# A change to a kernel

A Trainium2 kernel in Tile. Each change is traced through the code before it is run; then its result is given, and at the end why.

## The inputs

From the reference program:

~~~python
D_MODEL = 1024
BATCH = 1
SEQ = 256
DEPTH = 2
N_A_LAYERS = DEPTH // 2
N_B_LAYERS = DEPTH - N_A_LAYERS
S5_GROUP = 16
S5_GROUPS = D_MODEL // S5_GROUP
S5_STATE = 64
DT_MIN = 1e-3
DT_MAX = 1e-1
N_HEADS = 16
HEAD_DIM = D_MODEL // N_HEADS
Q_BLOCK = 128
N_EXPERT_GROUPS = 4
EXPERTS_PER_GROUP = 8
N_EXPERTS = N_EXPERT_GROUPS * EXPERTS_PER_GROUP
TOP_K = 2
D_EXPERT = D_MODEL // 4
EPS = 1e-6
NEG = -1e30
kernel_name = "yoco_s5_fox_hier_moe_adaln"
~~~

The reference program's inputs, by name, type and shape:

~~~text
x: float32 [1, 256, 1024]
c: float32 [1, 1024]
ln_g: float32 [2, 2, 1024]
ada_w: float32 [2, 2, 1024, 3072]
ada_b: float32 [2, 2, 3072]
s5_w_in: float32 [1, 1024, 1024]
s5_lambda_re: float32 [1, 64, 64]
s5_lambda_im: float32 [1, 64, 64]
s5_log_dt: float32 [1, 64]
s5_b_re: float32 [1, 64, 64, 16]
s5_b_im: float32 [1, 64, 64, 16]
s5_c_re: float32 [1, 64, 16, 64]
s5_c_im: float32 [1, 64, 16, 64]
s5_d: float32 [1, 1024]
s5_w_out: float32 [1, 1024, 2048]
kv_g: float32 [1024]
kv_ada_w: float32 [1024, 2048]
kv_ada_b: float32 [2048]
kv_w: float32 [1024, 2064]
kv_fb: float32 [16]
k_norm_g: float32 [64]
fox_w_qg: float32 [1, 1024, 2048]
fox_q_norm_g: float32 [1, 64]
fox_w_o: float32 [1, 1024, 1024]
moe_wg: float32 [2, 1024, 4]
moe_bg: float32 [2, 4]
moe_we: float32 [2, 1024, 32]
moe_be: float32 [2, 32]
moe_w1: float32 [2, 32, 1024, 256]
moe_w3: float32 [2, 32, 1024, 256]
moe_w2: float32 [2, 32, 256, 1024]
~~~

## The kernel

This version passes the check below. Parts that the changes do not touch are left out, as marked.

~~~python
import math
from contextlib import ExitStack
from types import SimpleNamespace
import concourse.bass as bass
import concourse.tile as tile
from concourse import mybir
from concourse._compat import with_exitstack
from concourse.masks import make_identity
F32 = mybir.dt.float32
F32R = mybir.dt.float32r
BF = mybir.dt.bfloat16
I32 = mybir.dt.int32
AF = mybir.ActivationFunctionType
OP = mybir.AluOpType
AX = mybir.AxisListType.X
PSUM = bass.MemoryType.PSUM
D = 1024
T = 256
KD = 8
NE = 32
CAP = 32
NQ = NE // 4
EPS = 1e-6
BIG = 1e30
MAGIC = 12582912.0
LN2_HI = 0.693145751953125
LN2_LO = 1.4286067653e-06
C_C, C_LNG, C_KVG, C_ADAB, C_FB = 0, 8, 40, 48, 136
C_KG, C_QG = 137, 138
C_RB, C_LRE, C_LIM, C_LDT, C_GB, C_S5D, C_N = 140, 212, 244, 276, 308, 340, 356
@with_exitstack
def trunk(ctx: ExitStack, tc: tile.TileContext, A, out, ring=10, ring2=4, ring3=5, ring4=3, ring5=4, lpb=2, TK=2):
    nc = tc.nc
    V, S, G, PE = nc.vector, nc.scalar, nc.gpsimd, nc.tensor
    ENGINES = {e.engine for e in (V, S, G, PE)}
    const = ctx.enter_context(tc.tile_pool(name="const", bufs=1))
    small = ctx.enter_context(tc.tile_pool(name="small", bufs=2))
    wpool = ctx.enter_context(tc.tile_pool(name="ring", bufs=ring))
    slots = [wpool] * ring
    turn_ = [0]
    psum = ctx.enter_context(tc.tile_pool(name="psum", bufs=1, space=PSUM))
    def acc_tile():
        return psum.tile([128, 512], F32, tag="acc", name="acc", bufs=4)
    def mm_tile():
        return psum.tile([128, 512], F32, tag="mm", name="mm", bufs=4)
    ahead, later = [], []
    def new_slot():
        turn_[0] = (turn_[0] + 1) % len(slots)
        return slots[turn_[0]].tile([128, 2048], F32, tag="w", name="w")
    def fetch(src):
        t = new_slot()
        nc.sync.dma_start(t, src)
        return t
    def block(name, *idx):
        for i, (b, t) in enumerate(ahead):
            if b == (name, idx):
                del ahead[i]
                return t
        if (name, idx) in later:
            later.remove((name, idx))
        return fetch(A[name][idx])
    def prefetch(name, *idx):
        ahead.append(((name, idx), fetch(A[name][idx])))
    def set_slots(*pools):
        at = sorted(((j + 0.5) / n, i) for i, (_, n) in enumerate(pools) for j in range(n))
        slots[:] = [pools[i][0] for _, i in at]
    def grow(es, name, n, side="left"):
        pool = es.enter_context(tc.tile_pool(name=name, bufs=n, side=side))
        extra.append((pool, n))
        set_slots((wpool, ring), *extra)
    extra = []
    def shrink():
        extra.clear()
        set_slots((wpool, ring))
    cols = const.tile([128, C_N], F32, name="cols")
    nc.scalar.dma_start(cols, A["cols"])
    h = const.tile([128, 2, D], F32, name="h")
    nc.scalar.dma_start(h, A["x"].rearrange("(i p) d -> p i d", p=128))
    smallw = const.tile([128, KD, 88], F32, name="smallw")
    ident = const.tile([128, 128], F32, name="ident")
    make_identity(nc, ident)
    tri = const.tile([128, 128], F32, name="tri")
    trib = const.tile([128, 128], BF, name="trib")
    onesb = const.tile([128, 128], BF, name="onesb")
    V.memset(onesb, 1.0)
    ones = const.tile([128, 128], F32, name="ones")
    V.memset(ones, 1.0)
    slot = const.tile([128, CAP], F32, name="slot")
    G.iota(slot, pattern=[[1, CAP]], base=1, channel_multiplier=0, allow_small_or_imprecise_dtypes=True)
    desc = const.tile([128, NE], F32, name="desc")
    G.iota(desc, pattern=[[-1, NE]], base=NE, channel_multiplier=0, allow_small_or_imprecise_dtypes=True)
    nhalf = const.tile([128, 16], F32, name="nhalf")
    V.memset(nhalf, -0.5)
    hpi = const.tile([128, 1], F32, name="hpi")
    V.memset(hpi, math.pi / 2)
    sc = const.tile([128, KD], F32, name="sc")
    S.activation(sc, cols[:, C_C:C_C + KD], AF.Silu)
    sc32 = const.tile([128, KD, 32], F32, name="sc32")
    V.tensor_copy(sc32, sc[:, :, None].to_broadcast([128, KD, 32]))
    diag = const.tile([128, 32], F32, name="diag")
    for q in range(4):
        r = slice(32 * q, 32 * q + 32)
        G.tensor_copy(diag[r, :], ident[r, r])
    def bands(w):
        return w.rearrange("p (k q i) -> p q k i", q=4, i=32)
    def as_columns(ps, n, dst, bias):
        t = small.tile([128, 512], F32, tag="rows", name="bandsum", bufs=1)
        v = t[:, 0:32 * n].rearrange("p (k i) -> p k i", i=32)
        V.tensor_tensor(v, ps[:, 0:32 * n].rearrange("p (k i) -> p k i", i=32),
                        diag[:, None, :].to_broadcast([128, n, 32]), op=OP.mult)
        V.tensor_reduce(dst, v, axis=AX, op=OP.add)
        V.tensor_tensor(dst, dst, bias, op=OP.add)
    def ada_cols(name, bias, lng, sh, g):
        ps = mm_tile()
        for k in range(KD):
            w = bands(block(name, k))
            for q in range(4):
                PE.matmul(ps[32 * q:32 * q + 32, :], sc32[:, k, :], w[:, q], start=k == 0, stop=k == KD - 1)
            if k < KD - 1:
                yield
        m = small.tile([128, 16], F32, tag="mod", name="mod")
        as_columns(ps, 16, m, cols[:, bias:bias + 16])
        V.tensor_copy(sh, m[:, 0:8])
        V.scalar_tensor_tensor(g, m[:, 8:16], 1.0, cols[:, lng:lng + 8], op0=OP.add, op1=OP.mult)
        yield
    pick = const.tile([128, 2, 128], F32, name="pick")
# ... lines 127 to 129 left out
    def ada_cols_pe(name, j, put):
        ps = mm_tile()
        for b, w in enumerate([block(name, j, b) for b in range(4)]):
            for kk in range(2):
                for q in range(4):
                    PE.matmul(ps[32 * q:32 * q + 32, 0:256], sc32[:, 2 * b + kk, :],
                              bands(w[:, 1024 * kk:1024 * kk + 1024])[:, q],
                              start=b + kk == 0, stop=b == 3 and kk == 1)
        put(ps)
        yield
    def ada_gate_pe(name, j, li, gbc, at_once=False):
        ps = mm_tile() if at_once else acc_tile()
        rows = small.tile([128, 512], F32, tag="rows", name="rows", bufs=1)
        G.memset(rows, 0.0)
        for n in range(2):
            nc.scalar.dma_start(rows[32 * n:32 * n + 1, :], A["gbias"][li, n:n + 1, :])
        for b, w in enumerate([block(name, j, b) for b in range(4)]):
            for q in range(4):
                PE.matmul(ps[32 * q:32 * q + 32, :], sc32[:, 2 * b + q // 2, :], w[:, 512 * q:512 * q + 512],
                          start=b == 0, stop=b == 3)
            if not at_once:
                yield
        ins = V.tensor_tensor(rows, ps, rows, op=OP.add)
        if not at_once:
            tc.keep_in_program_order(ins)
        yield
        for n in range(2):
            pt = mm_tile()
            PE.matmul(pt, pick[:, n, :], rows, start=True, stop=True)
            S.activation(gbc[:, 512 * n:512 * n + 512], pt, AF.Copy)
    def silu_row(pool):
        o = pool.tile([128, D], F32, name="scr")
        for n in range(2):
            pt = mm_tile()
            for k in range(4):
                PE.matmul(pt[:, 128 * k:128 * k + 128], sc[:, 4 * n + k:4 * n + k + 1].to_broadcast([128, 128]), ident,
                          start=True, stop=True)
            S.activation(o[:, 512 * n:512 * n + 512], pt, AF.Copy)
        return o
    def ada_cols_v(name, j, sc_row, dst, bias, lng=None):
        for b in range(4):
            w = block(name, j, b)
            for c in range(2):
                wc = w[:, 1024 * c:1024 * c + 1024]
                V.tensor_tensor_reduce(wc, wc, sc_row, 1.0, 0.0, op0=OP.mult, op1=OP.add,
                                       accum_out=dst[:, 2 * b + c:2 * b + c + 1])
                yield
        V.tensor_tensor(dst, dst, cols[:, bias:bias + 8], op=OP.add)
        if lng is not None:
            V.scalar_tensor_tensor(dst, dst, 1.0, cols[:, lng:lng + 8], op0=OP.add, op1=OP.mult)
    def as_shift(bias, sh):
        return lambda ps: as_columns(ps, 8, sh, cols[:, bias:bias + 8])
    def as_gain(bias, lng, g):
        def put(ps):
            as_columns(ps, 8, g, cols[:, bias + 8:bias + 16])
            V.scalar_tensor_tensor(g, g, 1.0, cols[:, lng:lng + 8], op0=OP.add, op1=OP.mult)
        return put
    def run(g, n=99):
        for _ in range(n):
            if next(g, 0) == 0:
                return
    def mod_tiles(name):
        return (const.tile([128, KD], F32, name="sh" + name), const.tile([128, KD], F32, name="g" + name))
    def gate_tile(pool):
        return pool.tile([128, D], F32, tag="gbc", name="gbc", bufs=1)
    def new_ssq():
        return small.tile([128, 2, 2], F32, tag="ssq", name="ssq")
    def square(ssq, i, n):
        S.activation(mm_tile(), h[:, i, 512 * n:512 * n + 512], AF.Square, accum_out=ssq[:, i, n:n + 1])
    def rms(ssq, xs, i):
        ms = small.tile([128, 1], F32, tag="ms", name="ms")
        V.tensor_scalar(ms, ssq[:, i, 0:1], 1.0 / D, EPS, op0=OP.mult, op1=OP.add)
        V.scalar_tensor_tensor(ms, ssq[:, i, 1:2], 1.0 / D, ms, op0=OP.mult, op1=OP.add)
        rstd = small.tile([128, 1], F32, tag="rstd", name="rstd")
        G.tensor_tensor(rstd, ms, nhalf[:, 0:1], op=OP.pow)
        V.tensor_scalar(xs[:, i, :], h[:, i, :], rstd, None, op0=OP.mult)
    def across(xs, kk, pt):
        for k2 in range(2):
            k = 2 * kk + k2
            for i in range(2):
                PE.transpose(pt[:, 256 * k2 + 128 * i:256 * k2 + 128 * i + 128],
                             xs[:, i, 128 * k:128 * k + 128], ident)
        return pt
    def modulate(xs, sh, g, dst, done=None):
        for kk in range(4):
            pt = done[kk] if done else across(xs, kk, mm_tile())
            o = dst(kk)
            for k2 in range(2):
                k = 2 * kk + k2
                src = pt[:, 256 * k2:256 * k2 + 256]
                if k2 % 2:
                    V.tensor_scalar(o[:, k2, :], src, g[:, k:k + 1], sh[:, k:k + 1], op0=OP.mult, op1=OP.add)
                else:
                    S.activation(o[:, k2, :], src, AF.Identity, bias=sh[:, k:k + 1], scale=g[:, k:k + 1])
    def add(src, i, n):
        s = slice(512 * n, 512 * n + 512)
        V.tensor_tensor(h[:, i, s], src, h[:, i, s], op=OP.add)
    def add_gated(src, gbc, i, n, pool, tag="res", bufs=2):
        t = pool.tile([128, 512], F32, tag=tag, name=tag, bufs=bufs)
        V.tensor_tensor(t, src, gbc[:, 512 * n:512 * n + 512], op=OP.mult)
        add(t, i, n)
    def exp_parts(pool, x, shape, both=True):
        def t(n):
            return pool.tile(shape, F32, tag="ex" + n, name="ex" + n, bufs=1)
        n, f, p, e = t("n"), t("f"), t("p"), t("e")
        ei = pool.tile(shape, I32, tag="exi", name="exi", bufs=1)
        V.tensor_scalar(n, x, 1.0 / math.log(2.0), MAGIC, op0=OP.mult, op1=OP.add)
        V.tensor_scalar(n, n, -MAGIC, -126.0, op0=OP.add, op1=OP.max)
        V.tensor_scalar(n, n, 127.0, None, op0=OP.min)
# ... lines 239 to 244 left out
        V.tensor_scalar(e, n, 127.0, 8388608.0, op0=OP.add, op1=OP.mult)
        V.tensor_copy(ei, e)
        two = ei.bitcast(F32)
        V.tensor_tensor(p, p, two, op=OP.mult)
        return p, two
    def router(l, sh, g):
        sw = smallw[:, :, 16 + 36 * l:52 + 36 * l]
        c36 = small.tile([128, 36], F32, tag="c36", name="c36", bufs=1)
        t = small.tile([128, 512], F32, tag="rows", name="wsh", bufs=1)[:, :36 * KD].rearrange("p (k e) -> p k e", e=36)
        V.tensor_tensor(t, sw, sh[:, :, None].to_broadcast([128, KD, 36]), op=OP.mult)
        V.tensor_reduce(c36, t.rearrange("p k e -> p e k"), axis=AX, op=OP.add)
        pc = mm_tile()
        PE.matmul(pc[:, :36], ones, c36, start=True, stop=True)
        V.tensor_tensor(c36, pc[:, :36], cols[:, C_RB + 36 * l:C_RB + 36 * l + 36], op=OP.add)
        V.tensor_tensor(sw, sw, g[:, :, None].to_broadcast([128, KD, 36]), op=OP.mult)
        return c36
    orders = [[(n, (l, q, j)) for q in range(NQ) for n, m in (("wa", 8), ("wb", 4)) for j in range(m)]
              for l in range(2)]
    def load(l):
        while orders[l] and len(ahead) < len(slots) - 1:
            n, i = orders[l].pop(0)
            prefetch(n, *i)
    def moe(l, sh, g, gbc, c36, slots_):
        es = ExitStack()
        if slots_:
            grow(es, f"ring2{l}", slots_)
        ma = es.enter_context(tc.tile_pool(name=f"moe{l}", bufs=1))
        def rows_tile(n):
            return ma.tile([128, KD, 128], F32, tag="xg", name=n, bufs=3)
        hTs = [rows_tile("hT") for _ in range(2)]
        sw = smallw[:, :, 16 + 36 * l:52 + 36 * l]
        mb = []
        rstd = ma.tile([128, 2], F32, name="rstds")
        def across(i, n):
            pt = mm_tile()
            for k4 in range(4):
                k = 4 * n + k4
                PE.transpose(pt[:, 128 * k4:128 * k4 + 128], h[:, i, 128 * k:128 * k + 128], ident)
            o = hTs[i][:, 4 * n:4 * n + 4, :]
            src = pt.rearrange("p (k t) -> p k t", k=4)
            if i:
                V.tensor_copy(o, src)
            else:
                S.activation(o, src, AF.Copy)
        def norm(ssq):
            ms = small.tile([128, 2], F32, tag="ms2", name="ms2")
            V.tensor_scalar(ms, ssq[:, :, 0], 1.0 / D, EPS, op0=OP.mult, op1=OP.add)
            V.scalar_tensor_tensor(ms, ssq[:, :, 1], 1.0 / D, ms, op0=OP.mult, op1=OP.add)
            G.tensor_tensor(rstd, ms, nhalf[:, 0:2], op=OP.pow)
        def t2(n, w):
            return ma.tile([128, 2, w], F32, name=n)
# ... lines 296 to 299 left out
        selb = ma.tile([128, 2, NE], BF, name="selb")
        pls = []
        def logits(i, n):
            if not pls:
                pls.append(acc_tile())
            for k in range(4 * n, 4 * n + 4):
                PE.matmul(pls[0][:, 64 * i:64 * i + 36], hTs[i][:, k, :], sw[:, k],
                          start=k == 0 and i == 0, stop=k == KD - 1, skip_group_check=True)
        def route_tile(pl, i):
            V.scalar_tensor_tensor(lg[:, i], pl[:, 64 * i:64 * i + 36], rstd[:, i:i + 1], c36, op0=OP.mult, op1=OP.add)
            yield
            gl = lg[:, i, 0:4]
            def rank_first(x, w, mx):
                V.tensor_reduce(mx[:, i], x, axis=AX, op=OP.max)
                yield
                V.scalar_tensor_tensor(cand[:, i, 0:w], x, mx[:, i], desc[:, NE - w:], op0=OP.is_equal, op1=OP.mult)
                yield
                V.tensor_reduce(top[:, i], cand[:, i, 0:w], axis=AX, op=OP.max)
                yield
# ... lines 319 to 335 left out
        def weigh():
            V.tensor_tensor(ge, lg[:, :, 0:4], gm.to_broadcast([128, 2, 4]), op=OP.subtract)
            V.tensor_tensor(e2, m2, m1, op=OP.subtract)
            S.activation(ge, ge, AF.Exp)
            S.activation(e2, e2, AF.Exp)
            pr = mm_tile()
            PE.matmul(pr[:, 0:32], trib, selb[:, 0, :], start=True, stop=True)
            PE.matmul(pr[:, 32:64], onesb, selb[:, 0, :], start=True, stop=False)
            PE.matmul(pr[:, 32:64], trib, selb[:, 1, :], start=False, stop=True)
            PE.matmul(pr[:, 64:96], onesb, selb[:, 0, :], start=True, stop=False)
            PE.matmul(pr[:, 64:96], onesb, selb[:, 1, :], start=False, stop=True)
            V.scalar_tensor_tensor(rk.rearrange("p i e -> p (i e)"), pr[:, 0:64], 1.0,
                                   selb.rearrange("p i e -> p (i e)"), op0=OP.add, op1=OP.mult)
            most = ma.tile([128, 1], F32, name="most")
            mosti = ma.tile([128, 1], I32, name="mosti")
# ... lines 351 to 353 left out
        def gate_values():
            V.tensor_reduce(gs, ge, axis=AX, op=OP.add)
            V.scalar_tensor_tensor(r1, e2, 1.0, gs, op0=OP.add, op1=OP.mult)
            V.reciprocal(w1, r1)
            V.tensor_tensor(e2, e2, w1, op=OP.mult)
            for i in range(2):
                V.tensor_scalar(gates[:, i], o1[:, i], w1[:, i], None, op0=OP.mult)
                V.scalar_tensor_tensor(gates[:, i], o2[:, i], e2[:, i], gates[:, i], op0=OP.mult, op1=OP.add)
        scs, xgs, Ps, acc = {}, {}, {}, []
        shp = [128, 4, CAP]
        def place(q):
            P = mb[0].tile([128, 2, 4, CAP], F32, tag="P", name="P", bufs=2)
            Pr = mb[0].tile([128, 2, 4, CAP], F32, tag="Pr", name="Pr", bufs=1)
            e = slice(4 * q, 4 * q + 4)
            for i in range(2):
                V.tensor_tensor(P[:, i], slot[:, None, :].to_broadcast(shp), rk[:, i, e, None].to_broadcast(shp),
                                op=OP.is_equal)
                V.tensor_scalar(Pr[:, i], P[:, i], rstd[:, i:i + 1], None, op0=OP.mult)
            Ps[q] = P, Pr
        def gather(q):
            Pr = Ps[q][1]
            xg = xgs[q] = rows_tile("xg")
            for n in range(2):
                px = mm_tile()
                for c4 in range(4):
                    c = 4 * n + c4
                    for i in range(2):
                        PE.matmul(px[:, 128 * c4:128 * c4 + 128], h[:, i, 128 * c:128 * c + 128],
                                  Pr[:, i].rearrange("p a b -> p (a b)"), start=i == 0, stop=i == 1)
                for c4 in range(4):
                    c = 4 * n + c4
                    src = px[:, 128 * c4:128 * c4 + 128]
                    if c4 % 2:
                        V.tensor_scalar(xg[:, c], src, g[:, c:c + 1], sh[:, c:c + 1], op0=OP.mult, op1=OP.add)
                    else:
                        S.activation(xg[:, c], src, AF.Identity, bias=sh[:, c:c + 1], scale=g[:, c:c + 1])
        def spread(q):
            P = Ps.pop(q)[0]
            e = slice(4 * q, 4 * q + 4)
            pS = mm_tile()
            for i in range(2):
                V.tensor_tensor(P[:, i], P[:, i], gates[:, i, e, None].to_broadcast(shp), op=OP.mult)
                PE.transpose(pS[:, 128 * i:128 * i + 128], P[:, i].rearrange("p a b -> p (a b)"), ident)
            Sc = scs[q] = mb[0].tile([128, T], F32, tag="Sc", name="Sc", bufs=2)
            V.tensor_copy(Sc, pS[:, :T])
        def turned(a):
            pa = mm_tile()
            for f in range(2):
                PE.transpose(pa[:, 128 * f:128 * f + 128], a[:, 128 * f:128 * f + 128], ident)
            aT = mb[0].tile([128, 256], F32, tag="aT", name="aT", bufs=2)
            V.tensor_copy(aT, pa[:, 0:256])
            return aT
        def first(q, between):
            xg = xgs.pop(q)
            ph = mm_tile()
            for k in range(KD):
                w = block("wa", l, q, k)
                for s in range(4):
                    PE.matmul(ph[32 * s:32 * s + 32, :], xg[:, k, 32 * s:32 * s + 32],
                              w[:, 512 * s:512 * s + 512], start=k == 0, stop=k == KD - 1)
                if k in between:
                    between[k]()
            a = mb[0].tile([128, 256], F32, tag="a", name="a", bufs=2)
            S.activation(a, ph[:, 0:256], AF.Silu)
            V.tensor_tensor(a, a, ph[:, 256:512], op=OP.mult)
            return a
        def second(q, aT, y, n):
            py = mm_tile()
            for f in range(2):
                w = block("wb", l, q, 2 * n + f)
                for s in range(4):
                    PE.matmul(py[32 * s:32 * s + 32, :], aT[:, 128 * f + 32 * s:128 * f + 32 * s + 32],
                              w[:, 512 * s:512 * s + 512], start=f == 0, stop=f == 1)
            c = slice(512 * n, 512 * n + 512)
            V.tensor_tensor(y[:, c], py, gbc[:, c], op=OP.mult)
        def scatter(q, y, n, done=None):
            for i in range(2):
                PE.matmul(acc[i][n], scs[q][:, 128 * i:128 * i + 128], y[:, 512 * n:512 * n + 512],
                          start=q == 0, stop=q == NQ - 1, skip_group_check=True)
                if done:
                    done(i, n, acc[i][n])
        def overflow(rv):
            with tc.If(rv > CAP):
                gov = t2("gov", NE)
                V.tensor_scalar(gov, rk, float(CAP) + 0.5, None, op0=OP.is_gt)
                V.tensor_tensor(gov, gov, gates, op=OP.mult)
                hnT = [rows_tile("hnT") for _ in range(2)]
                for i in range(2):
                    x = mb[0].tile([128, D], F32, tag="y", name="xn", bufs=2)
                    V.tensor_scalar(x, h[:, i], rstd[:, i:i + 1], None, op0=OP.mult)
                    for kk in range(2):
                        pt = mm_tile()
                        for k4 in range(4):
                            k = 4 * kk + k4
                            o = pt[:, 128 * k4:128 * k4 + 128]
                            PE.transpose(o, x[:, 128 * k:128 * k + 128], ident)
                            V.tensor_scalar(hnT[i][:, k, :], o, g[:, k:k + 1], sh[:, k:k + 1],
                                            op0=OP.mult, op1=OP.add)
                with tc.For_i(0, NQ, 1) as q:
                    gcol = t2("gcol", 4)
                    nc.sync.dma_start(gcol, gov.rearrange("p i (q s) -> p i q s", s=4)[:, :, bass.ds(q, 1), :]
                                      .rearrange("p i o s -> p i (o s)"))
                    for s in range(4):
                        c = slice(512 * s, 512 * s + 512)
                        def part(name, j):
                            w = mb[0].tile([128, 2, 512], F32, tag="y", name="ow", bufs=2)
                            nc.sync.dma_start(w, A[name][l, bass.ds(q, 1), 2 * j:2 * j + 2, :, c]
                                              .rearrange("o k p n -> p (o k) n"))
                            return w
                        ph = [mm_tile() for _ in range(2)]
                        for kp in range(4):
                            w = part("wa", kp)
                            for i in range(2):
                                for kk in range(2):
                                    PE.matmul(ph[i], hnT[i][:, 2 * kp + kk, :], w[:, kk],
                                              start=kp + kk == 0, stop=kp == 3 and kk == 1)
                        aTs = []
                        for i in range(2):
                            a = mb[0].tile([128, 256], F32, tag="a", name="oa", bufs=2)
                            S.activation(a, ph[i][:, 0:256], AF.Silu)
                            V.scalar_tensor_tensor(a, a, gcol[:, i, s:s + 1], ph[i][:, 256:512],
                                                   op0=OP.mult, op1=OP.mult)
                            aTs.append(turned(a))
                        for n in range(2):
                            w = part("wb", n)
                            py = [mm_tile() for _ in range(2)]
                            for f in range(2):
                                for i in range(2):
                                    PE.matmul(py[i], aTs[i][:, 128 * f:128 * f + 128], w[:, f],
                                              start=f == 0, stop=f == 1)
                            for i in range(2):
                                add_gated(py[i], gbc, i, n, mb[0], "y", 2)
        def start(gated, ssq, fill, after):
            with tc.manual_schedule(engines=ENGINES):
                steps = [gated(i) for i in range(2)]
                for st in steps:
                    next(st)
                for i, st in enumerate(steps):
                    next(st)
                    across(i, 1)
                    square(ssq, i, 1)
                    logits(i, 1)
                after()
                mb.append(es.enter_context(tc.tile_pool(name=f"moeb{l}", bufs=1, side="right")))
                norm(ssq)
                step(fill, 4)
                for _ in zip(*[route_tile(pls[0], i) for i in range(2)]):
                    pass
                mosti = weigh()
                place(0)
                gather(0)
                gate_values()
            load(l)
            return mosti
        def experts(mosti, fill, done, tail=()):
            y = None
            for q in range(NQ):
                last = q == NQ - 1
                work = {}
                if last:
                    scatter(q - 1, y, 1)
                    overflow(nc.values_load(mosti[0:1, 0:1], min_val=0, max_val=T))
                elif q:
                    work[1] = lambda y=y: scatter(q - 1, y, 1)
                a = first(q, work)
                if q == 0:
                    step(fill, 99)
                    acc[:] = [[acc_tile() for _ in range(2)] for _ in range(2)]
                if not last:
                    place(q + 1)
                    gather(q + 1)
                spread(q)
                aT = turned(a)
                y = mb[0].tile([128, D], F32, tag="y", name="y", bufs=2)
                second(q, aT, y, 0)
                if last:
                    scatter(q, y, 0, done)
                second(q, aT, y, 1)
                if last:
                    scatter(q, y, 1, done)
                else:
# ... lines 535 to 547 left out
    def step(work, n=1):
        for _ in range(n):
            while work and next(work[0], 0) == 0:
                work.pop(0)
    t32 = [128, 32]
    uy = ExitStack()
    yp = uy.enter_context(tc.tile_pool(name="uy", bufs=1, side="right"))
    gb00 = gate_tile(yp)
    uT = yp.tile([128, 8, T], F32, name="uT")
    s5 = ExitStack()
    sp = s5.enter_context(tc.tile_pool(name="s5", bufs=1))
    hnT = sp.tile([128, KD, T], F32, name="hnT")
    braw = sp.tile([128, 2, 32, 32], F32, name="braw")
    craw = sp.tile([128, 2, 32, 32], F32, name="craw")
    hp = ExitStack()
    hpool = hp.enter_context(tc.tile_pool(name="hn0", bufs=1))
# ... lines 564 to 567 left out
    jmp = hpool.tile([128, 128], F32, name="jmp")
    G.iota(jmp, pattern=[[1, 128]], base=0, channel_multiplier=-1, allow_small_or_imprecise_dtypes=True)
    def st(n):
        return sp.tile(t32, F32, name=n)
# ... lines 572 to 574 left out
    def turn(x):
        V.tensor_scalar(rnd, x, MAGIC, -MAGIC, op0=OP.add, op1=OP.add)
        V.tensor_tensor(x, x, rnd, op=OP.subtract)
    TWO_PI = 2 * math.pi * (1 - 1e-7)
    p, two = exp_parts(sp, ldt, t32)
    V.tensor_tensor(dt, p, two, op=OP.add)
    V.tensor_tensor(th, lim, dt, op=OP.mult)
    V.tensor_scalar(th, th, 1.0 / (2 * math.pi), None, op0=OP.mult)
    turn(th)
    V.tensor_scalar(th2, th, 2.0, None, op0=OP.mult)
    turn(th2)
    V.tensor_scalar(tE, th, 128.0, None, op0=OP.mult)
    turn(tE)
    cosT = sp.tile([128, 32, 64], F32, name="cosT")
    sinT = sp.tile([128, 32, 64], F32, name="sinT")
    tix = sp.tile([128, 64], F32, name="tix")
# ... lines 591 to 598 left out
    V.tensor_tensor(z, lre, dt, op=OP.mult)
    p, two = exp_parts(sp, z, t32)
    V.tensor_tensor(mag, p, two, op=OP.add)
    V.scalar_tensor_tensor(em1, two, -1.0, p, op0=OP.add, op1=OP.add)
    V.tensor_tensor(mag2, mag, mag, op=OP.mult)
# ... lines 604 to 616 left out
    xs = hpool.tile([128, 2, D], F32, name="xs")
# ... lines 618 to 620 left out
    are, aim = st("are"), st("aim")
    kre = sp.tile([128, 2, 32], F32, name="kre")
    kim = sp.tile([128, 2, 32], F32, name="kim")
    Ere, Eim = st("Ere"), st("Eim")
    V.tensor_tensor(hs, hs, hs, op=OP.mult)
    V.tensor_tensor(hE, hE, hE, op=OP.mult)
    V.tensor_scalar(am1, hs, -2.0, 1.0, op0=OP.mult, op1=OP.add)
    V.tensor_tensor(are, am1, mag, op=OP.mult)
    V.tensor_tensor(am1, am1, em1, op=OP.mult)
    V.scalar_tensor_tensor(am1, hs, -2.0, am1, op0=OP.mult, op1=OP.add)
    V.tensor_tensor(aim, mag, sin1, op=OP.mult)
    V.tensor_scalar(hE, hE, -2.0, 1.0, op0=OP.mult, op1=OP.add)
    V.tensor_tensor(Ere, hE, mag2, op=OP.mult)
    V.tensor_tensor(Eim, sE, mag2, op=OP.mult)
    V.tensor_tensor(den, lre, lre, op=OP.mult)
    V.tensor_tensor(tmp, lim, lim, op=OP.mult)
    V.tensor_tensor(den, den, tmp, op=OP.add)
    V.reciprocal(den, den)
    V.tensor_tensor(cre, am1, lre, op=OP.mult)
    V.tensor_tensor(tmp, aim, lim, op=OP.mult)
    V.tensor_tensor(cre, cre, tmp, op=OP.add)
    V.tensor_tensor(cre, cre, den, op=OP.mult)
    V.tensor_tensor(cim, aim, lre, op=OP.mult)
    V.tensor_tensor(tmp, am1, lim, op=OP.mult)
    V.tensor_tensor(cim, cim, tmp, op=OP.subtract)
    V.tensor_tensor(cim, cim, den, op=OP.mult)
# ... lines 647 to 652 left out
    half = sp.tile([128, 2], F32, name="half")
# ... lines 654 to 656 left out
    keep = sp.tile([128, 2, 64], F32, name="keep")
    V.memset(keep, 1.0)
    V.memset(keep[:, :, 0:1], 0.0)
    V.tensor_scalar(tri, jmp, 0.0, None, op0=OP.is_ge)
    V.tensor_scalar(trib, jmp, 0.0, None, op0=OP.is_gt)
# ... lines 662 to 668 left out
    modulate(xs, sh00, g00, lambda kk: hnT[:, 2 * kk:2 * kk + 2, :], turned_xs)
    def drive_u(m, ps):
        if m not in wu and m // 2 not in wu:
            wu[m // 2] = block("win", m // 2)
        w = wu[m // 2].rearrange("p (k c) -> p k c", k=8)
        for k in range(KD):
            for hh in range(2):
                for v in range(2):
                    c0 = 128 * (m % 2) + 64 * hh
                    PE.matmul(ps[64 * v:64 * v + 64, 128 * hh:128 * hh + 128], w[:, k, c0:c0 + 64], hnT[:, k, v::2],
                              start=k == 0 and hh == 0, stop=k == KD - 1, skip_group_check=True)
        S.activation(uT[:, m, :], ps[:, :T], AF.Copy)
# ... lines 681 to 683 left out
    lp = s5.enter_context(tc.tile_pool(name="s5loop", bufs=1))
# ... lines 685 to 691 left out
    kds = [sp.tile([128, 2, 2, 64], F32, name=f"kd{j}") for j in range(2)]
# ... lines 693 to 698 left out
    def prepare_b(m):
        p4 = slice(4 * m, 4 * m + 4)
        ab = lp.tile([128, 2, 2, 2, 2, 32], F32, tag="ab", name="ab", bufs=1)
        t1 = lp.tile([128, 2, 4, 32], F32, tag="abt", name="abt", bufs=1)
        t2 = lp.tile([128, 2, 4, 32], F32, tag="abu", name="abu", bufs=1)
# ... lines 704 to 707 left out
        def halves(x):
            return x.rearrange("p (h q) c -> p h (q c)", h=2)
        def at(ri, v):
            return ab[:, ri, :, v].rearrange("p h q c -> p h (q c)")
# ... lines 712 to 716 left out
    def flip_b(m):
        pt = mm_tile()
        ab = bzs[m]
        for hh in range(2):
            for ri in range(2):
                o = 256 * hh + 128 * ri
                PE.transpose(pt[:, o:o + 128], ab[:, ri, hh].rearrange("p v q c -> p (v q c)"), ident)
        bz = bzs[m] = lp.tile([128, 2, 2, 2, 128], F32, tag="bz", name="bz", bufs=1)
        for pr in range(2):
            S.activation(bz[:, pr].rearrange("p v r s -> p (v r s)"), pt, AF.Copy, scale=half[:, pr:pr + 1])
    def prepare_c(m):
        p4 = slice(4 * m, 4 * m + 4)
        cz = lp.tile([128, 3, 2, 4, 32], F32, tag="cz", name="cz", bufs=2)
        t1 = lp.tile([128, 2, 2, 4, 32], F32, tag="ct1", name="ct1", bufs=1)
        t2 = lp.tile([128, 2, 2, 4, 32], F32, tag="ct2", name="ct2", bufs=1)
# ... lines 732 to 746 left out
    def direct(m, pk):
        cz, _ = czs[m]
        for q in range(4):
            o = slice(32 * (q % 2), 32 * (q % 2) + 32)
            for ri in range(2):
                PE.matmul(pk[o, 32 * (q // 2):32 * (q // 2) + 32], braw[:, ri, 4 * m + q, :], cz[:, ri, 0, q, :],
                          start=ri == 0, stop=ri == 1)
    def direct_d(m, pk):
        kd = czs[m][1]
        for q in range(2):
            r = slice(32 * q, 32 * q + 32)
            V.tensor_tensor(kd[r, :, 0, r], pk[r, 0:64].rearrange("p (h c) -> p h c", h=2), kd[r, :, 0, r], op=OP.add)
    def drive(m):
        m1 = lp.tile([128, 2, 2, 4, 64], F32, tag="m1", name="m1", bufs=lpb)
        m2 = lp.tile([128, 2, 2, 4, 64], F32, tag="m2", name="m2", bufs=lpb)
# ... lines 762 to 776 left out
    def scan(m, hf):
        m1, m2 = ms_[m][:2]
        if not hf:
            rt = lp.tile([128, 2, 4, 64], F32, tag="rt", name="rt", bufs=1)
# ... lines 781 to 786 left out
        if not hf:
            p4 = slice(4 * m, 4 * m + 4)
            carry = lp.tile([128, 2, 4], F32, tag="carry", name="carry", bufs=2)
            c2 = lp.tile([128, 2, 4], F32, tag="c2", name="c2", bufs=2)
# ... lines 791 to 797 left out
    def turn_back(m):
        m1, m2, _ = ms_[m]
        p4 = slice(4 * m, 4 * m + 4)
        for dst, tab in ((m1, cosT), (m2, sinT)):
            V.tensor_tensor(dst.rearrange("p h r a j -> p (h r) a j"), m2.rearrange("p h r a j -> p (h r) a j"),
                            tab[:, None, p4, :].to_broadcast([128, 4, 4, 64]), op=OP.mult)
# ... lines 804 to 822 left out
    def value(m):
        if m % 2 == 0:
            wval[m // 2] = block("woutv", m // 2)
        for t in range(2):
            for n in range(2):
                c0 = 1024 * (m % 2) + 512 * n
                PE.matmul(val[t][n], uT[:, m, 128 * t:128 * t + 128], wval[m // 2][:, c0:c0 + 512],
                          start=m == 0, stop=m == 7)
# ... lines 831 to 859 left out
    M = moe(0, sh01, g01, gb01, router(0, sh01, g01), ring2)
    step(side, 99)
    gp = uy.enter_context(tc.tile_pool(name="gate", bufs=1, side="right"))
    vg = gp.tile([128, 2, D], F32, name="vg")
    uH, uL = (gp.tile([128, KD, T], F32R, name=n) for n in ("uH", "uL"))
# ... lines 865 to 868 left out
    def split_u(m):
        S.activation(uH[:, m], uT[:, m], AF.Copy)
        V.tensor_tensor(uL[:, m], uT[:, m], uH[:, m].bitcast(F32), op=OP.subtract)
    def split_w(w):
        o = gp.tile([128, 2, 512], F32R, tag="ws", name="ws", bufs=3)
        S.activation(o[:, 0], w, AF.Copy)
        V.tensor_tensor(o[:, 1], w, o[:, 0].bitcast(F32), op=OP.subtract)
        return o
    def gated(pg, i, n):
        sg = gp.tile([128, 512], F32, tag="sg", name="sg", bufs=2)
        S.activation(sg, pg, AF.Sigmoid)
        yield
        V.tensor_tensor(sg, sg, vg[:, i, 512 * n:512 * n + 512], op=OP.mult)
        add(sg, i, n)
        yield
# ... lines 884 to 910 left out
    def after():
        uy.close()
        grow(more, "ring3", ring3, "right")
    mosti = M.start(lambda i: gated(pg[i], i, 1), ssq, fill, after)
    ssq2 = new_ssq()
    def add_square(i, n, src):
        add(src, i, n)
        square(ssq2, i, n)
# ... lines 919 to 923 left out
    ap = es.enter_context(tc.tile_pool(name="heads", bufs=1))
    e2 = ExitStack()
    tp = e2.enter_context(tc.tile_pool(name="fox", bufs=1, side="right"))
    ev = ExitStack()
    vp = ev.enter_context(tc.tile_pool(name="values", bufs=1, side="right"))
# ... lines 929 to 934 left out
    VP = [9, 9, 4, 3]
# ... lines 936 to 940 left out
    def quarters(b):
        return (0, 2, 1, 3) if b == ("wo", 3) else range(4)
    def split_next():
# ... lines 944 to 953 left out
        o = tp.tile([128, 2, 512], F32R, tag="ws", name="ws", bufs=3)
# ... lines 955 to 957 left out
    def quarter():
        while len(ready) < 3 and (todo or rest_blocks or rest):
            split_next()
        turns[0] += 1
        if turns[0] % VP[turns[0] // 20 % 4] == 0:
            step(vwork)
        return ready.pop(0)
    between = []
    def tick(n=1):
        for _ in range(n):
            while between and next(between[0], 0) == 0:
                between.pop(0)
    def hn_parts(xs, sh, g, also=None):
        o = tp.tile([128, KD, 2, T], F32R, tag="hn", name="hn", bufs=1)
# ... lines 972 to 976 left out
        for kk in range(4):
            xf = tp.tile([128, 2, T], F32, tag="xf", name="xf", bufs=2)
# ... lines 979 to 991 left out
    xs = tp.tile([128, 2, D], F32, tag="xs", name="xs", bufs=1)
# ... lines 993 to 997 left out
    kn = ap.tile([128, 2, 16, 66], F32, name="kn")
    qn = ap.tile([128, 2, 16, 66], F32, name="qn")
    v = vp.tile([128, 2, D], F32, name="v")
    G.memset(kn[:, :, :, 65:66], 1.0)
    G.memset(qn[:, :, :, 64:65], 1.0)
    pz = acc_tile()
    def forget_logits(kk, x):
        for k2 in range(2):
            k = 2 * kk + k2
            PE.matmul(pz[:16, :T], smallw[:, k, 0:16], x[:, k2, :], start=k == 0, stop=k == KD - 1)
    hk = hn_parts(xs, shkv, gkv, forget_logits)
    def project(src, n, use):
        pk = [acc_tile() for _ in range(2)]
        for k in range(KD):
            w = quarter()
            for a, b in ((0, 0), (1, 0), (0, 1)):
                for i in range(2):
                    PE.matmul(pk[i], src[:, k, a, 128 * i:128 * i + 128], w[:, b],
                              start=k + a + b == 0, stop=k == KD - 1 and b == 1)
            tick()
        between.append(use(n, pk))
    gqk = tp.tile([128, 1], F32, name="gqk")
    V.tensor_tensor(gqk, cols[:, C_KG:C_KG + 1], cols[:, C_QG:C_QG + 1], op=OP.mult)
    V.tensor_scalar(gqk[0:64], gqk[0:64], 1.0 / 8, None, op0=OP.mult)
    def head_norm(dst):
        def use(n, pk):
            ss = [ap.tile([128, 8], F32, tag="ss", name="ss", bufs=2) for _ in range(2)]
            rs = [ap.tile([128, 8], F32, tag="rs", name="rs", bufs=2) for _ in range(2)]
            sqs = []
            for i in range(2):
                sq = tp.tile([128, 512], F32, tag="xf", name="sq", bufs=2)
# ... lines 1029 to 1042 left out
    def use_v(n, pk):
        for i in range(2):
            S.activation(v[:, i, 512 * n:512 * n + 512], pk[i], AF.Copy)
        yield
    def forget_gates():
        zT = ap.tile([16, T], F32, name="zT")
# ... lines 1049 to 1053 left out
        def a32(n):
            return ap.tile(t32, F32, name="f_" + n)
# ... lines 1056 to 1058 left out
        V.tensor_tensor(fa, fa, fz, op=OP.min)
# ... lines 1060 to 1062 left out
        V.tensor_tensor(fe, p, two, op=OP.add)
        V.tensor_scalar(fs, fe, 2.0, None, op0=OP.add)
        V.reciprocal(fs, fs)
        V.tensor_tensor(fs, fs, fe, op=OP.mult)
        V.tensor_tensor(f2, fs, fs, op=OP.mult)
# ... lines 1068 to 1071 left out
        V.scalar_tensor_tensor(fp, fp, 1.0, fs, op0=OP.add, op1=OP.mult)
        V.tensor_scalar(fz, fz, 0.0, None, op0=OP.min)
# ... lines 1074 to 1081 left out
    mask = vp.tile([128, 2, 128], F32, name="mask")
# ... lines 1083 to 1086 left out
    def turned_heads(hg):
        ts = hts[hg] = []
        for src, nm in ((kn, "kA"), (qn, "qA")):
            dst = ap.tile([66, 4, T], F32, tag=nm, name=nm, bufs=1)
# ... lines 1091 to 1104 left out
    def weights(hg):
        kA, qA = hts.pop(hg)
        prs = hps[hg] = []
        for qt in range(2):
            w = 128 * (qt + 1)
            pr = vp.tile([128, 4, w], F32, tag=f"pr{qt}", name="pr", bufs=1)
            prs.append(pr)
            mx = small.tile([128, 4], F32, tag="mx", name="mx")
            sm = small.tile([128, 4], F32, tag="sm", name="sm")
# ... lines 1114 to 1131 left out
    def turned_weights(hg):
# ... lines 1133 to 1136 left out
        pT = vp.tile([128, 4, 3, 128], F32, tag="pT", name="pT", bufs=2)
# ... lines 1138 to 1152 left out
    def ahead_of_moe():
        while todo:
            b = todo.pop(0)
            rest_blocks.append(b)
            prefetch(*b)
        while later:
            n, i = later.pop(0)
            prefetch(n, *i)
        while gate_blocks:
            prefetch(*gate_blocks.pop(0))
        load(1)
    def release():
        es.close()
        grow(er, "ring4", ring4)
        ahead_of_moe()
        return
        yield
    def both(*gs):
        gs = list(gs)
        while gs:
            for g in list(gs):
                if next(g, 0) == 0:
                    gs.remove(g)
                else:
                    yield
# ... lines 1178 to 1206 left out
        V.tensor_scalar(o, o, 1.0, 0.5, op0=OP.add, op1=OP.mult)
        V.tensor_tensor(o, po.rearrange("p (a t) -> p a t", a=2), o, op=OP.mult)
    def split_values(hg):
        o = sgT[:, 2 * hg:2 * hg + 2, :]
        hi, lo = oT[:, 2 * hg:2 * hg + 2, 0, :], oT[:, 2 * hg:2 * hg + 2, 1, :]
        S.activation(hi, o, AF.Copy)
        V.tensor_tensor(lo, o, hi.bitcast(F32), op=OP.subtract)
    def out_proj(hg):
        for c in quarters(("wo", hg)):
            w = quarter()
            m, n = 2 * hg + c // 2, c % 2
            for i in range(2):
                for a, b in ((0, 0), (1, 0), (0, 1)):
                    PE.matmul(wacc[i][n], oT[:, m, a, 128 * i:128 * i + 128], w[:, b],
                              start=m + a + b == 0, stop=m == 7 and b == 1)
            if hg < 3:
                tick(1 + c % 2)
# ... lines 1224 to 1233 left out
    sgT = tp.tile([128, 8, T], F32, tag="xs", name="sgT", bufs=1)
# ... lines 1235 to 1250 left out
    oT = tp.tile([128, KD, 2, T], F32R, tag="hn", name="oT", bufs=1)
# ... lines 1252 to 1271 left out
    M = moe(1, sh11, g11, gb11, c36, 0)
# ... lines 1273 to 1277 left out
    def added(i):
        yield
        add(wacc[i][1], i, 1)
        yield
    mosti = M.start(added, ssq, fill, lambda: None)
    def add_out(i, n, src):
        add(src, i, n)
        c = slice(512 * n, 512 * n + 512)
        nc.sync.dma_start(out[0, 128 * i:128 * i + 128, c], h[:, i, c])
    M.experts(mosti, fill, add_out)
    er.close()
def layouts(x, c, ln_g, ada_w, ada_b, s5_w_in, s5_lambda_re, s5_lambda_im, s5_log_dt, s5_b_re, s5_b_im,
# ... lines 1290 to 1293 left out
    def col(a):
        return np.asarray(a).reshape(-1, 128).T
# ... lines 1296 to 1305 left out
    cols[:, C_S5D:C_S5D + 16] = np.tile(np.asarray(s5_d[0]).reshape(16, 64).T, (2, 1))
# ... lines 1307 to 1310 left out
    def pairs(a):
        return np.asarray(a).reshape(32, 2, 64).transpose(1, 2, 0).reshape(128, 32)
# ... lines 1313 to 1327 left out
    def by_state(re, im):
        o = np.zeros((2, 64, 2, 32, 2, 16), f)
        for ri, a in enumerate((re, im)):
            a = np.asarray(a).reshape(32, 2, 64, 16)
            for s in range(2):
                o[s, :, ri, :, s] = a[:, s].transpose(1, 0, 2)
        return o.reshape(128, 2, 32, 32)
    s5b = by_state(s5_b_re[0], s5_b_im[0])
    s5c = by_state(np.asarray(s5_c_re[0]).transpose(0, 2, 1), np.asarray(s5_c_im[0]).transpose(0, 2, 1))
    def rows(w, per):
        k, n = w.shape
        return w.reshape(k // 128 // per, per, 128, n).transpose(0, 2, 1, 3).reshape(-1, 128, per * n)
    def chunks(w):
        n = w.shape[1] // 512
        return w.reshape(2, 4, 128, n, 512).transpose(3, 0, 2, 1, 4).reshape(n, 2, 128, 2048)
    def bands(w):
        n = w.shape[1] // 256
        return w.reshape(8, 128, n, 256).transpose(2, 1, 0, 3).reshape(n, 128, 2048)
    d = {"x": np.asarray(x)[0], "cols": cols, "smallw": smallw, "s5b": s5b, "s5c": s5c}
    def over(w):
        return w.T.reshape(4, 2, 128, D).transpose(0, 2, 1, 3).reshape(4, 128, 2 * D)
    def sets(w, turned=()):
        return np.stack([over(w[:, D * j:D * j + D]) if j in turned else rows(w[:, D * j:D * j + D], 2)
                         for j in range(w.shape[1] // D)])
# ... lines 1352 to 1362 left out
    w13 = np.concatenate([np.asarray(moe_w1), np.asarray(moe_w3)], axis=-1)
    d["wa"] = w13.reshape(2, NQ, 4, KD, 128, 512).transpose(0, 1, 3, 4, 2, 5).reshape(2, NQ, KD, 128, 2048)
    d["wb"] = (np.asarray(moe_w2).reshape(2, NQ, 4, 2, 128, 2, 512).transpose(0, 1, 5, 3, 4, 2, 6)
               .reshape(2, NQ, 4, 128, 2048))
    return {n: np.ascontiguousarray(a) for n, a in d.items()}
def kernel(**inputs):
    import concourse.bacc as bacc
    from concourse.bass_utils import run_bass_kernel_spmd
    arrays = layouts(**inputs)
    nc = bacc.Bacc("TRN2", target_bir_lowering=False, num_devices=1)
    A = {n: nc.dram_tensor(n, a.shape, mybir.dt.from_np(a.dtype), kind="ExternalInput").ap()
         for n, a in arrays.items()}
    out = nc.dram_tensor("out_0_dram", (1, T, D), F32, kind="ExternalOutput").ap()
    with tile.TileContext(nc, schedule_with_timeline_sim=True) as tc:
        trunk(tc, A, out)
    r = run_bass_kernel_spmd(nc, [arrays], core_ids=[0])
    return r.results[0]["out_0_dram"]
~~~

## The check

Each version is built for the chip and then run in the instruction-level simulator with its race detector on. The run must end, and the outputs must be finite and agree with the reference within bounds. A version can fail by a data race, a semaphore race, a deadlock, NaN or inf, wrong values, a read of memory that it has not written, or a refusal by the build. The simulator fills memory that was never written with NaN and refuses most reads of bytes that still belong to an earlier tile. Tile gives a tile its slot at its first write; tiles of one tag take their slots in the order in which the code first writes them, while other ready work may be reordered; a deadlock over slots is found when the kernel is built.

## Change 1, to the kernel above

~~~diff
--- before.py
+++ after.py
@@ -29,7 +29,7 @@
 C_KG, C_QG = 137, 138
 C_RB, C_LRE, C_LIM, C_LDT, C_GB, C_S5D, C_N = 140, 212, 244, 276, 308, 340, 356
 @with_exitstack
-def trunk(ctx: ExitStack, tc: tile.TileContext, A, out, ring=10, ring2=4, ring3=5, ring4=3, ring5=4, lpb=2, TK=2):
+def trunk(ctx: ExitStack, tc: tile.TileContext, A, out, ring=12, ring2=4, ring3=5, ring4=3, ring5=4, lpb=2, TK=2):
     nc = tc.nc
     V, S, G, PE = nc.vector, nc.scalar, nc.gpsimd, nc.tensor
     ENGINES = {e.engine for e in (V, S, G, PE)}
@@ -95,8 +95,8 @@
     V.memset(hpi, math.pi / 2)
     sc = const.tile([128, KD], F32, name="sc")
     S.activation(sc, cols[:, C_C:C_C + KD], AF.Silu)
-    sc32 = const.tile([128, KD, 32], F32, name="sc32")
-    V.tensor_copy(sc32, sc[:, :, None].to_broadcast([128, KD, 32]))
+    def sc32(k):
+        return sc[:, k:k + 1].to_broadcast([128, 32])
     diag = const.tile([128, 32], F32, name="diag")
     for q in range(4):
         r = slice(32 * q, 32 * q + 32)
@@ -115,7 +115,7 @@
         for k in range(KD):
             w = bands(block(name, k))
             for q in range(4):
-                PE.matmul(ps[32 * q:32 * q + 32, :], sc32[:, k, :], w[:, q], start=k == 0, stop=k == KD - 1)
+                PE.matmul(ps[32 * q:32 * q + 32, :], sc32(k), w[:, q], start=k == 0, stop=k == KD - 1)
             if k < KD - 1:
                 yield
         m = small.tile([128, 16], F32, tag="mod", name="mod")
@@ -132,7 +132,7 @@
         for b, w in enumerate([block(name, j, b) for b in range(4)]):
             for kk in range(2):
                 for q in range(4):
-                    PE.matmul(ps[32 * q:32 * q + 32, 0:256], sc32[:, 2 * b + kk, :],
+                    PE.matmul(ps[32 * q:32 * q + 32, 0:256], sc32(2 * b + kk),
                               bands(w[:, 1024 * kk:1024 * kk + 1024])[:, q],
                               start=b + kk == 0, stop=b == 3 and kk == 1)
         put(ps)
@@ -145,7 +145,7 @@
             nc.scalar.dma_start(rows[32 * n:32 * n + 1, :], A["gbias"][li, n:n + 1, :])
         for b, w in enumerate([block(name, j, b) for b in range(4)]):
             for q in range(4):
-                PE.matmul(ps[32 * q:32 * q + 32, :], sc32[:, 2 * b + q // 2, :], w[:, 512 * q:512 * q + 512],
+                PE.matmul(ps[32 * q:32 * q + 32, :], sc32(2 * b + q // 2), w[:, 512 * q:512 * q + 512],
                           start=b == 0, stop=b == 3)
             if not at_once:
                 yield
@@ -270,7 +270,7 @@
             grow(es, f"ring2{l}", slots_)
         ma = es.enter_context(tc.tile_pool(name=f"moe{l}", bufs=1))
         def rows_tile(n):
-            return ma.tile([128, KD, 128], F32, tag="xg", name=n, bufs=3)
+            return ma.tile([128, KD, 128], F32, tag="xg", name=n, bufs=2)
         hTs = [rows_tile("hT") for _ in range(2)]
         sw = smallw[:, :, 16 + 36 * l:52 + 36 * l]
         mb = []
@@ -362,7 +362,7 @@
         scs, xgs, Ps, acc = {}, {}, {}, []
         shp = [128, 4, CAP]
         def place(q):
-            P = mb[0].tile([128, 2, 4, CAP], F32, tag="P", name="P", bufs=2)
+            P = mb[0].tile([128, 2, 4, CAP], F32, tag="P", name="P", bufs=1)
             Pr = mb[0].tile([128, 2, 4, CAP], F32, tag="Pr", name="Pr", bufs=1)
             e = slice(4 * q, 4 * q + 4)
             for i in range(2):
@@ -437,9 +437,9 @@
                 gov = t2("gov", NE)
                 V.tensor_scalar(gov, rk, float(CAP) + 0.5, None, op0=OP.is_gt)
                 V.tensor_tensor(gov, gov, gates, op=OP.mult)
-                hnT = [rows_tile("hnT") for _ in range(2)]
+                hnT = [mb[0].tile([128, KD, 128], F32, tag="y", name="hnT", bufs=2) for _ in range(2)]
                 for i in range(2):
-                    x = mb[0].tile([128, D], F32, tag="y", name="xn", bufs=2)
+                    x = rows_tile("xn").rearrange("p k n -> p (k n)")
                     V.tensor_scalar(x, h[:, i], rstd[:, i:i + 1], None, op0=OP.mult)
                     for kk in range(2):
                         pt = mm_tile()
@@ -456,7 +456,7 @@
                     for s in range(4):
                         c = slice(512 * s, 512 * s + 512)
                         def part(name, j):
-                            w = mb[0].tile([128, 2, 512], F32, tag="y", name="ow", bufs=2)
+                            w = new_slot()[:, 0:1024].rearrange("p (k n) -> p k n", k=2)
                             nc.sync.dma_start(w, A[name][l, bass.ds(q, 1), 2 * j:2 * j + 2, :, c]
                                               .rearrange("o k p n -> p (o k) n"))
                             return w
@@ -482,7 +482,9 @@
                                     PE.matmul(py[i], aTs[i][:, 128 * f:128 * f + 128], w[:, f],
                                               start=f == 0, stop=f == 1)
                             for i in range(2):
-                                add_gated(py[i], gbc, i, n, mb[0], "y", 2)
+                                t = rows_tile("ot")[:, 0:4, :].rearrange("p k n -> p (k n)")
+                                V.tensor_tensor(t, py[i], gbc[:, 512 * n:512 * n + 512], op=OP.mult)
+                                PE.matmul(acc[i][n], ident, t, start=False, stop=False, skip_group_check=True)
         def start(gated, ssq, fill, after):
             with tc.manual_schedule(engines=ENGINES):
                 steps = [gated(i) for i in range(2)]
@@ -510,7 +512,7 @@
             for q in range(NQ):
                 last = q == NQ - 1
                 work = {}
-                if last:
+                if q == NQ // 2:
                     scatter(q - 1, y, 1)
                     overflow(nc.values_load(mosti[0:1, 0:1], min_val=0, max_val=T))
                 elif q:
@@ -519,10 +521,10 @@
                 if q == 0:
                     step(fill, 99)
                     acc[:] = [[acc_tile() for _ in range(2)] for _ in range(2)]
+                spread(q)
                 if not last:
                     place(q + 1)
                     gather(q + 1)
-                spread(q)
                 aT = turned(a)
                 y = mb[0].tile([128, D], F32, tag="y", name="y", bufs=2)
                 second(q, aT, y, 0)
@@ -1369,7 +1371,7 @@
     import concourse.bacc as bacc
     from concourse.bass_utils import run_bass_kernel_spmd
     arrays = layouts(**inputs)
-    nc = bacc.Bacc("TRN2", target_bir_lowering=False, num_devices=1)
+    nc = bacc.Bacc("TRN2", target_bir_lowering=False, num_devices=1, dynamic_dma_scratch_size=1024)
     A = {n: nc.dram_tensor(n, a.shape, mybir.dt.from_np(a.dtype), kind="ExternalInput").ap()
          for n, a in arrays.items()}
     out = nc.dram_tensor("out_0_dram", (1, T, D), F32, kind="ExternalOutput").ap()
~~~

### Trace

1. The diff, hunk by hunk.
- `ring` 10 → 12: two more tag "w" slots in `wpool`, 2048 × 4 = 8 KiB per partition each.
- `sc32` tile removed. A stride-0 view of `sc` becomes the stationary operand in three matmul sites.
- Tag "xg": bufs 3 → 2.
- Tag "P": bufs 2 → 1.
- `overflow`: `hnT` moves to tag "y", `x` to tag "xg".
- `part`: `w` comes from `new_slot()`, a ring pool, tag "w".
- `add_gated` is replaced by a tag "xg" tile `t` and an identity matmul into `acc[i][n]`.
- `overflow` is called at q = 4 instead of q = 7.
- `spread(q)` moves ahead of `place(q + 1)`.
- `dynamic_dma_scratch_size=1024`.

2. Space. The ring grows by 16 KiB. Against that: `sc32` frees 1 KiB in every phase, "xg" 4 KiB and "P" 1 KiB in the MoE phases, and the scratch frees 15 KiB if 1024 replaces the 16 KiB that the Trainium skill, "SBUF — State Buffer", gives for the descriptor scratch. Outside the MoE phases 16 − 1 − 15 = 0. The net growth is nil, so no sum is formed. No printed DMA is issued from `G`; all use `nc.sync` or `nc.scalar`.

3. `sc32(k)`. `sc` is written by `S.activation(sc, ...)` before any call. The view is SBUF, fp32, 128 partitions, 32 columns of step 0, and holds the values the removed copy held. The output rows `32 * q:32 * q + 32` still match 32 columns. The Trainium skill does not say whether a step of 0 is refused on a stationary operand; the printed `silu_row` builds the same form at width 128. The risk is small.

4. Tag "xg" with two slots. Both `hT` tiles take the slots; their last readers are the `logits` matmuls. `gather(0)` writes xg0 after `route_tile` and `weigh`, which depend on `logits`, so a slot is free. xg(q+1) is written after `first(q)` has popped and read xg(q). Two slots serve the main loop.

5. Tag "P" with one slot. The order is now `spread(q)`, then `place(q + 1)`. The last reader of P(q) is `PE.transpose(pS..., P[:, i]...)` in `spread(q)`, written before P(q+1). No cycle. Tag "Sc" (bufs=2): Sc(q) needs the release of Sc(q−2), whose last reader `scatter(q - 2, y, 1)` ran in trip q−1.

6. The last trip. At q = 7, `elif q` now sets `work[1]`, so `scatter(6, y, 1)` runs inside `first(7)`, before the `stop` matmuls of `scatter(7, ...)`. All eight groups are still summed.

7. Tiles alive at `overflow`, q = 4. xg4 is written and unread until `first(4)`, after the `If`: it holds one "xg" slot, leaving one. Inside the block, `x` for i = 0 is read by eight transposes and released, then `x` for i = 1 takes the slot, then each `t` in turn. One slot is enough, serially. Tag "y": y2 is finished; y3's last printed reader is `scatter(3, y, 1)` just before the block (the reader for n = 0 sits in lines 535 to 547, left out). Both `hnT` tiles get slots and nothing else in the block uses "y" any more. Tag "mm": `py` takes two of four, `turned` one. These close.

8. The accumulate into `acc`. `scatter(0, ..)` with `start=q == 0` wrote all 128 × 512 elements of each `acc[i][n]`. By the Trainium skill, "PSUM — Partial Sum Buffer", a matmul without the first flag adds where the written bit is set. `ident.T @ t` = `t`, so the gated overflow term is added, and it reaches `h` through `done`. `h` is not changed in mid-loop, so `gather(5..7)` still read the layer input. The values are right if the block runs.

9. `new_slot()` inside the `If`: is a "w" slot free? `load` runs `while orders[l] and len(ahead) < len(slots) - 1`, so `ahead` fills to one less than the slot count. For l = 0 after `after()`: 12 + 4 + 5 = 21 slots, 20 prefetched tiles, each written by `nc.sync.dma_start` and read only when `block` pops it. Per group there are 8 + 4 = 12 blocks. At the top of q = 4, 48 of 96 blocks are consumed and 48 remain, more than `ahead` can hold. Whether any line refills `ahead` at the end of a trip is left open, as lines 535 to 547 are left out. The printed lines give two cases.

10. Case without refill: the 20 tiles are used up during q = 1, later `block` calls fetch on demand, `ahead` is empty at q = 4 and `part` finds slots. `orders[l]` would then keep its remaining entries for ever, since `block` removes only from `ahead` and `later`. `load` is written as a top-up (`len(ahead) < ...`), and `ring`, `ring2`, `ring3` are sized for lookahead, which fits the refilled case better.

11. Case with refill: at the `If`, 20 tiles are live and their readers are `first(4)`, `second(4)` and later, all after the block. An `If` block is scheduled as one unit, so none of those is released inside it. `new_slot` advances `turn_` round the interleaved `slots` list, so 20 consecutive turns hold 20 positions and exactly one pool has one free slot: the pool at the next turn. The first `part("wa", 0)` takes it. The second, `part("wa", 1)`, advances `turn_` to the position of the oldest prefetched tile. If that position belongs to the same pool, it waits for the first `w` and gets it. The block traces 4 × (4 + 2) = 24 `part` calls, more than 21, so the turn visits every position, including all of `ring20` (4), `ring3` (5) and `ring` (12). At least two of those three pools are full with tiles read only after the block. That DMA needs a release that needs `first(4)`, which needs the block to end. This is a cycle.

12. Does the branch value matter? `rv > CAP` is a run-time test, but slots are assigned while the kernel is built, for the traced body, taken or not. Before the change, `part` used tag "y" and the block stood at q = 7, so the ring was never touched from inside it. For l = 1 the same count holds with 12 + 3 + 4 slots.

13. After the block, the 24 extra turns shift `turn_` by 3 modulo 21, so later prefetches wait on tiles other than the oldest. That is secondary and comes later.

14. Weighing. Steps 2 to 8 close. The one fault is step 11: ring slots requested inside the `If` at q = 4 while the prefetched blocks of groups 4 and 5 hold all but one of them. It rests on the printed bound `len(slots) - 1` and the round-robin over pools, with any refill site left out; if `ahead` were empty at q = 4 the version would pass. A space refusal is less likely, as the net growth is zero. The forecast is a deadlock over slots, found at build.

Verdict before the run: it deadlocks (chance of passing: 27 in 100).

### Result

The version deadlocked.

~~~text
DeadlockException: Deadlock detected!
Tile P_3207 (needed by I-3209, InstTensorTensor from kernel.py::369) is waiting for a slot of tag 'P' (without tag= or offset=, a tile's tag is its name) of pool 'moeb0' (bufs=1); all of that tag's slots are held by P_2723.
Tile xn_2814 (needed by I-2808, BassTileConditionalBlock from kernel.py::436) is waiting for a slot of tag 'xg' of pool 'moe0' (bufs=2); only 1 of that tag's slots is held (by xg_2729), but this control-flow block can't start until as many are free as its body uses.
If the tiles on a line above must be live at the same time, raise bufs= for their tag or give some of them another tag.
  line 1378, in kernel: with tile.TileContext(nc, schedule_with_timeline_sim=True) as tc:
~~~

## Trying a fix

The message says that the block holding `xn_2814` cannot start: tag "xg" has bufs=2 and `xg_2729` holds one. That tile is the group 4 gather, read only in `first(4)`, after the block. Step 7 took one free slot as enough, but the body uses both. `P_3207` waits for `P_2723`, whose reader `spread(4)` also follows the block, so it is a consequence. The early `overflow` call together with `bufs=2` set this off. A repair has to supply a point where no tile outside holds a tag of the body. After `first(4)` and before `gather(5)`, both "xg" and both "y" slots come free. There `a` is live, so "oa" needs its own tag. `new_slot()` may be the same slip, if prefetched tiles hold the ring, so `part` takes "xg".

~~~diff
--- before.py
+++ after.py
@@ -457,5 +457,5 @@
                         c = slice(512 * s, 512 * s + 512)
                         def part(name, j):
-                            w = new_slot()[:, 0:1024].rearrange("p (k n) -> p k n", k=2)
+                            w = rows_tile("ow").rearrange("p (a b) n -> p a (b n)", a=2)
                             nc.sync.dma_start(w, A[name][l, bass.ds(q, 1), 2 * j:2 * j + 2, :, c]
                                               .rearrange("o k p n -> p (o k) n"))
@@ -470,5 +470,5 @@
                         aTs = []
                         for i in range(2):
-                            a = mb[0].tile([128, 256], F32, tag="a", name="oa", bufs=2)
+                            a = mb[0].tile([128, 256], F32, tag="oa", name="oa", bufs=1)
                             S.activation(a, ph[i][:, 0:256], AF.Silu)
                             V.scalar_tensor_tensor(a, a, gcol[:, i, s:s + 1], ph[i][:, 256:512],
@@ -513,10 +513,9 @@
                 last = q == NQ - 1
                 work = {}
-                if q == NQ // 2:
-                    scatter(q - 1, y, 1)
-                    overflow(nc.values_load(mosti[0:1, 0:1], min_val=0, max_val=T))
-                elif q:
+                if q:
                     work[1] = lambda y=y: scatter(q - 1, y, 1)
                 a = first(q, work)
+                if q == NQ // 2:
+                    overflow(nc.values_load(mosti[0:1, 0:1], min_val=0, max_val=T))
                 if q == 0:
                     step(fill, 99)
~~~

At the new point `xg4` and `y3` have had their last printed reads, and P4 and `a` hold tags that the body does not use. `xn`, `ow` and `ot` pass through "xg" one after another, `hnT` holds both "y" slots, and each "oa" is read by `turned` before the next. "oa" adds 1 KiB, against 5 KiB that step 2 leaves in the MoE phases. The left-out lines and the space total are the remaining risks; a pass is likelier. Chance of passing: 77 in 100.

The patched version passed the check.

The run confirms that the moved block, with `ow` in "xg" and "oa" apart, gets its slots and passes; it was not run on a chip. The patch cures the fault for the check. It gives up the ring slots for `part`, and "oa" has one slot. The ring hunk guessed at left-out lines, no message named a "w" tile, and no run tested a hunk alone. The early call is not part of the "xg" cause: at q = 7 the call also stood before `first(q)`, with the gathered tile unread, so `bufs=2` would have left one slot there too. Nor does a repair need a point where no outside tile holds a tag of the body: the body's "xg" tiles could be given another tag.

## Why change 1 failed

The rule that decides the case comes from the message: a control-flow block cannot start until as many slots of a tag are free as its body uses. Taking turns inside the body does not lower that need when the block is admitted. The kernel before the change drew on "xg" inside the block too, for its two `hnT` tiles, but with `bufs=3`: one slot held by the gathered tile, two free.

On a chip. The build stops while the instructions are being ordered, so no program exists and nothing reaches a chip.

The trace in hindsight. The outcome was forecast rightly, by a wrong cause. Step 7 counted one free "xg" slot correctly, then closed falsely with "One slot is enough, serially." Step 11's "it waits for the first `w` and gets it" makes the same slip for a ring pool with one free slot.

Step 11 put the deadlock in the ring. The message names no "w" tile, so it does not bear that out, and the patched version takes `new_slot()` out of the block, so its pass does not test it. Its 20 live tiles and step 10's preference for refill rested on left-out lines, and step 12's "For l = 1 the same count holds" stands no firmer.

Step 14's "Steps 2 to 8 close" and "The one fault is step 11" are false. So is its claim that the version would pass "if `ahead` were empty at q = 4": the "xg" wait does not depend on `ahead`. The patched version settles steps 2 and 3 for build and simulator: the space fits, even with 1 KiB more for "oa", and `sc32(k)` is accepted.

To carry over. When a change moves a `tc.If` block, lowers `bufs`, or retags tiles inside the block, count for each tag the slots held by tiles that still have a reader after the block. At entry the rest must cover all slots that tiles first written in the body use; serial reuse inside the body does not lower that need.
